# A change to a kernel

A Trainium2 kernel in raw Bass. Each change is traced through the code before it is run; then its result is given, and at the end why.

## The inputs

From the reference program:

~~~python
D_MODEL = 1024
BATCH = 1
SEQ = 256
DEPTH = 2
GRID_W = 64
CTX_LEN = 256
EPS = 1e-6
ROPE_THETA = 10000.0
Q_BLOCK = 128
FOURIER_WIDTH = D_MODEL // 4
FOURIER_GROUPS = 4
FOURIER_GROUP_DIM = FOURIER_WIDTH // FOURIER_GROUPS
DIFF_WIDTH = D_MODEL - FOURIER_WIDTH
DIFF_HEAD_DIM = 64
DIFF_V_DIM = 2 * DIFF_HEAD_DIM
DIFF_HEADS = DIFF_WIDTH // DIFF_V_DIM
IN_WIDTH_EVEN = 3 * DIFF_WIDTH + FOURIER_WIDTH
ATTN_SCALE = DIFF_HEAD_DIM ** -0.5
LAMBDA_STD = 0.1
CONV_WIDTH = 31
D_FF = -(-8 * D_MODEL // (3 * 256)) * 256
HEAD_DIM = 64
CONV_CH = 256
CONV_WIDTH_2 = 3
HGRN_HEADS = 4
HGRN_DK = 64
HGRN_DV = 64
HGRN_QK = HGRN_HEADS * HGRN_DK
HGRN_WIDTH = HGRN_HEADS * HGRN_DV
CHUNK = 64
FOX_HEADS = 8
FOX_WIDTH = FOX_HEADS * HEAD_DIM
MIX_WIDTH = CONV_CH + HGRN_WIDTH + FOX_WIDTH
MIX_IN_SIZES = (CONV_CH, CONV_CH, CONV_CH,
                HGRN_QK, HGRN_QK, HGRN_WIDTH, HGRN_WIDTH,
                FOX_WIDTH, FOX_WIDTH, FOX_WIDTH, FOX_HEADS)
D_FF_2 = 2816
def setup_inputs(seed=0):
    out = dict(first_inputs(seed))
    for name, value in second_inputs(seed + 1).items():
        if name != "x":
            out[name + "_2"] = value
    return out
def setup_inputs(seed=0):
    import zlib
    import numpy as np
    out = dict(_drawn_inputs(seed))
    spreads = {}
    factors = {'ev_lambda_q2': 8.0,
     'od_pw1_b': 6.774,
     'od_dw_b': 3.988,
     'od_ln_b': 5.133,
     'od_pw2_b': 3.319,
     'ffn1_norm_2': 3.728,
     'hgrn_out_gain_2': 7.802,
     'fox_q_gain_2': 8.0,
     'fox_k_gain_2': 8.0,
     'ffn2_norm_2': 5.632}
    for name, (base, spread) in spreads.items():
        noise = np.random.default_rng([zlib.crc32(name.encode()), seed]).standard_normal(out[name].shape)
        drawn = base * np.exp(spread * noise) if base else spread * noise
        out[name] = __import__('jax').numpy.asarray(drawn.astype(out[name].dtype))
    for name, factor in factors.items():
        out[name] = (out[name] * factor).astype(out[name].dtype)
    return out
~~~

## The kernel

This version passes the check below. Parts that the changes do not touch are left out, as marked.

~~~python
from contextlib import ExitStack
import numpy as np
import concourse.bass as bass
from concourse import mybir
F32 = mybir.dt.float32
F32R = mybir.dt.float32r
U8 = mybir.dt.uint8
ALU = mybir.AluOpType
ACT = mybir.ActivationFunctionType
AX = mybir.AxisListType
P = 128
D = 1024
KD = D // P
T = 2
S = T * P
FF = 2816
KF = FF // P
NC = KF // 2
# ... lines 19 to 79 left out
    def at(self, name, key=0):
        return self.sem(name), 1 if self.known is None else self.known[name, key]
def row_tiles(w):
    return w.rearrange("(k p) n -> p k n", p=P)
def weight_slabs(A):
    slabs, first, dense = [], {}, []
    up0 = 2 * len(COLS5) + len(DOWN0)
    down1 = up0 + 2 * NC
    up1 = down1 + NC
# ... lines 89 to 112 left out
    def down(name, w):
        first[name] = len(dense)
        for s in range(w.shape[0] // (2 * P)):
            down_slab(w, s)
# ... lines 117 to 121 left out
        add(parts)
    def ada(l, mod, s):
        first["ada", l, mod, s] = len(slabs)
        v, c0, k0 = row_tiles(A["ada_w"][l, :, :]), mod * D + s // 2 * CH, 4 * (s % 2)
        def parts(slot):
            d = slot[:, :].rearrange("p (k n) -> p k n", k=4)
            return [(d[:, 2 * h:2 * h + 2, :], v[:, k0 + 2 * h:k0 + 2 * h + 2, c0:c0 + CH]) for h in range(2)]
        add(parts, False)
    def chunks(name, n, wa, ca, wb, cb, width=HALF):
        first[name] = len(dense)
        for c in range(n):
            for half in range(2):
                up_slab(wa, ca + c * width, wb, cb + c * width, half)
    def in_slab(c, half):
        w, (a, b) = A["ev_w_in"][0, :, :], COLS5[c]
        up_slab(w, a, w, b, half)
    first["w_in"] = len(dense)
    for half in range(2):
        for mod in range(2):
            for s in range(2):
                ada(0, mod, 2 * half + s)
        for c in range(2):
            in_slab(c, half)
    for half in range(2):
        in_slab(2, half)
    w_out = A["ev_w_out"][0, :, :]
    first["down0"] = first["w_in"] + 10
    for c in (3, 4):
        for half in range(2):
            in_slab(c, half)
    ada(0, 4, 0)
    for half in range(2):
        ada(0, 4, 1 + half)
        down_slab(w_out, DOWN0[half])
    ada(0, 4, 3)
    for s in DOWN0[2:]:
        down_slab(w_out, s)
    chunks("up0", NC, A["ffn_w1"][0, :, :], 0, A["ffn_w3"][0, :, :], 0)
    down("down1", A["ffn_w2"][0, :, :])
    chunks("up1", 4, A["od_pw1_w"][0, :, :], 0, A["od_pw1_w"][0, :, :], D)
    down("down2", A["od_pw2_w"][0, :, :])
    chunks("up2", NC, A["ffn_w1"][1, :, :], 0, A["ffn_w3"][1, :, :], 0)
    down("down3", A["ffn_w2"][1, :, :])
    p = 3
    for l in range(2):
        for kind in ("ffn1", "mix", "ffn2"):
            if kind == "mix":
                w = A["w_mix_in_2"][l, :, :]
                first[f"up{p}"] = len(dense)
                for a, b in MIX_COLS:
                    for half in range(2):
                        up_slab(w, a, w, b, half)
                wide_slab(w, MIX_LAST)
                p += 1
                down(f"down{p}", A["w_mix_out_2"][l, :, :])
            else:
                w = A[f"{kind}_w_in_2"][l, :, :]
                chunks(f"up{p}", NC, w, 0, w, FF)
                p += 1
                down(f"down{p}", A[f"{kind}_w_out_2"][l, :, :])
    assert (first["up0"], first["down1"], first["up1"], first["up2"]) == (up0, down1, up1, up2)
    return slabs, first, dense
COLS5 = [(0, HALF), (512, 2304), (768, 1024), (1280, 1536), (1792, 2048)]
MIX_COLS = [(768, 1024), (1792, 2048), (2304, 2560), (0, 512), (2816, 3072), (256, 1280)]
MIX_LAST = 1536
DOWN0 = (3, 0, 1, 2)
_QUARTERS = iter([(l, m, s) for l, m in ((0, 5), (1, 0), (1, 1), (1, 3), (1, 4), (1, 2), (1, 5)) for s in range(4)])
FFN_ADA = {0: [[next(_QUARTERS) for _ in range(n)] for n in (1, 1, 1, 2, 1, 1, 2, 1, 1, 2, 1)]}
DOWN_ADA = [[next(_QUARTERS) for _ in range(n)] for n in (1, 1, 1, 1, 1, 1, 1, 1, 0, 0, 0)]
CONV_ADA = [[next(_QUARTERS) for _ in range(n)] for n in (0, 1, 1, 0)]
FFN_ADA[2] = [[next(_QUARTERS) for _ in range(n)] for n in (0, 1, 0, 1, 0, 1, 0, 1, 0, 0, 0)]
ADA_HALVES = [(l, m, h) for l, m in ((0, 2), (0, 3), (0, 5), (1, 0), (1, 1), (1, 3), (1, 4), (1, 2), (1, 5))
              for h in range(2)]
def halves_of(units):
    done = [(l, m, s // 2) for l, m, s in units if s % 2]
    return [u for u in done if u[1] in (2, 5)], [u for u in done if u[1] not in (2, 5)]
ADA = [(0, m) for m in range(6)] + [(1, m) for m in (0, 1, 3, 4, 2, 5)]
DOWNS = [(4, 0), (NC, 1), (4, 0), (NC, 1), (NC, None), (4, None), (NC, None), (NC, None), (4, None), (NC, None)]
SHIFTED = {0: (0, 2), 1: (1, 0), 2: (1, 2)}
FFN_GATE = {0: (0, 5), 2: (1, 5)}
# ... lines 202 to 208 stand in the diff
def background(jobs):
    def run():
        for g in jobs:
            yield from g
    it = run()
    def step(n=1):
        for _ in range(n):
            next(it, None)
    return step
def program(nc, A, out, known):
    ctx = ExitStack()
    with ctx:
        counts = Counts(nc, ctx, known)
        up, at = counts.up, counts.at
        used_bytes = [-(-nc.sbuf_base // 32) * 32]
        def tile_at(name, shape, offset, dt=F32):
            return nc.alloc_sbuf_tensor_at(name, list(shape), dt, offset=offset)
        def place(name, shape, dt=F32, bytes_=4):
            size = bytes_ * int(np.prod(shape[1:]))
            o = used_bytes[0]
            used_bytes[0] += -(-size // 32) * 32
            return tile_at(name, shape, o, dt)
        raw = [place(f"raw{r}", [P, SLAB]) for r in range(RAW)]
        hi = [place(f"hi{r}", [P, SLAB], F32R) for r in range(RING)]
        lo = [place(f"lo{r}", [P, SLAB], F32R) for r in range(RING)]
        X = place("X", [P, T, D])
        scr_at = used_bytes[0]
        XTh = place("XTh", [P, KD, S], F32R)
        XTl = place("XTl", [P, KD, S], F32R)
        tmp_at = used_bytes[0]
        XN = place("XN", [P, T, D])
        FULL = place("FULL", [P, KD, S])
        ht_at = used_bytes[0]
        HTh = place("HTh", [P, KF, S], F32R)
        HTl = place("HTl", [P, KF, S], F32R)
        BLK = tile_at("BLK", [P, KF, S], ht_at)
        HTR = tile_at("HTR", [P, KF, S], ht_at + 4 * KF * S)
        gate_at = used_bytes[0]
        GATE = place("GATE", [P, 2, D])
        used_bytes[0] = gate_at + 14592
        IDENT = place("IDENT", [P, P])
        COLS = place("COLS", [P, A["cols"].shape[1]])
        CS = place("CS", [P, KD, 32])
        MODS = place("MODS", [P, 2, 4, KD])
        MODC = place("MODC", [P, 2, KD])
        cst_at = used_bytes[0]
        used_bytes[0] += 5120
        row_at = used_bytes[0]
        SG = place("SG", [P, T, HALF])
        HID = place("HID", [P, T, HALF])
        ST = place("ST", [P, 64])
        SUM = place("SUM", [P, P + 2])
        SUBG = place("SUBG", [P, 8])
        TABLE = place("TABLE", [P, 1])
        LAM = place("LAM", [P, 8])
        SS = place("SS", [P, T, 8])
        INV2 = place("INV2", [P, 8])
        LN = place("LN", [P, T, 8])
        assert used_bytes[0] <= nc.sbuf_usable_end, used_bytes[0]
        bank = [ctx.enter_context(nc.psum_tensor(f"bank{b}", [P, 512], F32)) for b in range(8)]
        acc = [[bank[4 + 2 * t + n] for n in range(2)] for t in range(T)]
        tok = [slice(t * P, (t + 1) * P) for t in range(T)]
        ROW = tile_at("ROW", [P, D], gate_at + 8192)
        UROW = tile_at("UROW", [P, T, 2560], ht_at)
        P0 = [tile_at(f"P0_{j}", [P, 2 * S], ht_at + 2048 * j) for j in range(2)]
        P1 = [tile_at(f"P1_{j}", [P, 2 * S], ht_at + (4096, 10240)[j]) for j in range(2)]
        AT = [tile_at(f"AT_{j}", [P, 4, P], ht_at + 12288 + 2048 * j) for j in range(2)]
        CTXh = tile_at("CTXh", [P, KD, S], ht_at + 20480, F32R)
        CTXl = tile_at("CTXl", [P, KD, S], ht_at + 28672, F32R)
        OROW = tile_at("OROW", [P, T, DW], ht_at + 20480)
        ZT = tile_at("ZT", [P, 2, S], ht_at + 26624)
        WB = tile_at("WB", [P, 2, P], ht_at + 28672)
        OSQ = tile_at("OSQ", [P, P], ht_at + 29696)
        U1 = tile_at("U1", [P, 2, 2 * S], ht_at + 32768)
        OT = tile_at("OT", [P, 4, S], ht_at + 32768)
        CX = tile_at("CX", [P, T, D], ht_at + 36864)
        QT = tile_at("QT", [P, HEADS1, S], ht_at + 36864)
        ROPE = tile_at("ROPE", [P, T, 2, 32], ht_at + 43008)
        LQ = tile_at("LQ", [P, 4, HD], ht_at + 43520)
        KT = [tile_at(f"KT{i}", [P, 2, 2 * S], (gate_at + 4096, tmp_at + 12288, row_at)[i]) for i in range(3)]
# ... lines 289 to 358 left out
        def tensor_engine(pe):
# ... lines 360 to 677 left out
            def down(p, xh, xl, late, order=None, before=None, after=None, head=None):
                nslab, d = DOWNS[p][0], first[f"down{p}"]
# ... lines 680 to 699 left out
                for s in range(1 if p == 0 else 0, nslab - 3):
                    ready(d + s)
                    if before:
                        before(s)
# ... lines 704 to 712 left out
                    if after:
                        after(s)
                for s in range(nslab - 3, nslab):
                    ready(d + s)
                    if before:
                        before(s)
# ... lines 719 to 753 left out
                turn(p, 1)
                ready(d + 1)
                columns_ready(p, 0, 1)
                products(1, 0)
                columns_ready(p, 1, 0)
                products(0, 1).then_inc(*up("used", d))
                columns_ready(p, 1, 1)
                products(1, 1).then_inc(*up("used", d + 1))
            def first_chunks(p, between, after):
                d = first[f"up{p}"]
                def products(c, half, t):
                    r = (d + 2 * c + half) % RING
                    for k in range(4):
                        if (c, t, k) == (1, 0, 2):
                            pe.wait_ge(*at("lo", d + 2 * c + half))
                        kk = 4 * half + k
                        last = three(bank[2 * c + t][:, :], XTh[:, kk, tok[t]], XTl[:, kk, tok[t]],
                                     hi[r][:, k * CH:(k + 1) * CH], lo[r][:, k * CH:(k + 1) * CH], kk == 0, kk == KD - 1)
                    return last
                for c in range(2):
                    for half in range(2):
                        if c == 0:
                            ready(d + half)
                            columns_ready(p, 0, half)
                        else:
                            pe.wait_ge(*at("hi", d + 2 + half))
                            pe.wait_ge(*at("lo_first", d + 2 + half))
                        products(c, half, 0)
                        if (c, half) == (1, 0):
                            turn(p, 1)
                            after()
                for c in range(2):
                    if c == 0:
                        columns_ready(p, 1, 0)
                    products(c, 0, 1).then_inc(*up("used", d + 2 * c))
                    if c:
                        between()
                    else:
                        columns_ready(p, 1, 1)
                    products(c, 1, 1).then_inc(*up("used", d + 2 * c + 1))
            def x_groups(c):
                return [(bank[2 * (c % 2) + t], XTh, XTl, t) for t in range(T)]
            def ffn(p):
                f, d = FFNS[p], first[f"up{p}"]
                def turn_chunk(c, b):
                    pe.wait_ge(*at("hidden", (f, c, 1)))
                    if c:
                        pe.wait_ge(*at("ht_lo", (f, c - 1)))
                    for k in range(2):
                        for t in range(T):
                            last = pe.transpose(b[:, k * S + t * P:k * S + (t + 1) * P], HID[:, t, k * P:(k + 1) * P],
                                                IDENT[:, :])
                    last.then_inc(*up("hid_turned", (f, c)))
                def ada_sums(c):
                    gates, shifts = halves_of(FFN_ADA[p][c - 2])
                    for l, mod, h in gates:
                        pe.wait_ge(*(at("added", (p, 1)) if h else at("xt_lo", (p, 1, 1))))
                        half_gate(l, mod, h, bank[5 + h])
                    for l, mod, h in shifts:
                        pe.wait_ge(*at("added", (p, 1)))
                        half_turn(l, mod, h, bank[7])
                if normed_first(p):
                    first_chunks(p, (lambda: None) if p in MOVED else (lambda: turn_chunk(0, bank[4])), lambda: None)
                else:
                    first_chunk(p)
                for c in range(2 if normed_first(p) else 1, NC):
                    if c >= 2:
                        pe.wait_ge(*at("hidden", (f, c - 2, 1)))
                    half_chunk(d + 2 * c, 0, x_groups(c))
                    if p not in MOVED:
                        turn_chunk(c - 1, bank[4])
                    if p in SHIFTED:
                        ada_sums(c)
                    half_chunk(d + 2 * c + 1, 1, x_groups(c))
                def turn_bank_free():
                    pe.wait_ge(*at("ht_lo", (f, NC - 2)))
                def late():
                    turn_chunk(NC - 1, bank[2])
                def last_hidden(s):
                    if p in MOVED or s == NC - 1:
                        pe.wait_ge(*at("ht_hi", (f, s)))
                        pe.wait_ge(*at("ht_lo", (f, s)))
                def ada_in_down(s):
                    for l, mod, h in halves_of(FFN_ADA[0][NC - 2 + s] if s < 2 else DOWN_ADA[s - 2])[1]:
                        half_turn(l, mod, h, bank[1])
                if p in SHIFTED:
                    pe.wait_ge(*at("gate_full", (*FFN_GATE[p], 1)))
# ... lines 841 to 847 stand in the diff
            def before_w_out(s):
                pe.wait_ge(*at("o_hi", DOWN0[s]))
                pe.wait_ge(*at("o_lo", DOWN0[s]))
            def last_pair():
                pe.wait_ge(*at("diff_out", N - 1))
                turn_pair(2, bank[3])
            down(0, XTh, XTl, last_pair, DOWN0, before_w_out)
            ffn(0)
            def forward(c):
                pe.wait_ge(*at("conv_const", 1))
                for o in range(T):
                    for kt in range(T):
                        pe.wait_ge(*at("gated", (c, kt)))
                        if c and kt == 0:
                            pe.wait_ge(*at("conv_zi", c - 1))
                        for cs in range(2):
                            last = pe.matmul(bank[4 + cs][0:FREQ, o * HALF:(o + 1) * HALF], FWD[:, kt, o, cs, :],
                                             UR[:, kt, c * HALF:(c + 1) * HALF], start=(kt == 0), stop=(kt == T - 1))
                last.then_inc(*up("conv_freq", c))
            def inverse(c):
                pe.wait_ge(*at("conv_zr", c))
                pe.wait_ge(*at("conv_in", 3))
                if c:
                    pe.wait_ge(*at("conv_row", (c - 1, 1)))
                pe.matmul(bank[6][:, :], INV[0:FREQ + 1, 0, :], ZR[0:FREQ + 1, c, :, :].rearrange("p o n -> p (o n)"),
                          start=True, stop=False)
                pe.wait_ge(*at("conv_zi", c))
                pe.matmul(bank[6][:, :], INV[0:FREQ, 1, :], ZI[c % 2][0:FREQ, :, :].rearrange("p o n -> p (o n)"),
                          start=False, stop=True).then_inc(*up("conv_rows", c))
            d = first["up1"]
            def taps():
                pe.wait_ge(*at("tap_in", 4))
                for cs in range(2):
                    for q in range(4):
                        rows = slice(32 * q, 32 * q + TAPS)
                        last = pe.matmul(bank[4 + q][0:FREQ, cs * HALF:(cs + 1) * HALF], TAPD[rows, cs, :], TAPW[rows, :],
                                         start=True, stop=True, tile_position=(32 * q, 0))
                last.then_inc(*up("tap_freq"))
            first_chunks(1, taps, lambda: None)
            for c in range(1, 4):
                if c == 1:
                    pe.wait_ge(*at("tap_row", 3))
                    forward(0)
                    continue
                pe.wait_ge(*at("biased", (c - 2, 1, 1)))
                half_chunk(d + 2 * c, 0, x_groups(c))
                inverse(c - 2)
                forward(c - 1)
                half_chunk(d + 2 * c + 1, 1, x_groups(c))
            def inverse_last():
                last = ((1, 0, ZR[0:FREQ + 1, 3, :, :], at("conv_zr", 3)), (0, 1, ZP[1][0:FREQ, :, :], at("conv_part", (3, 0))),
                        (0, 0, ZP[0][0:FREQ, :, :], at("conv_part", (3, 1))), (0, 1, ZI[1][0:FREQ, :, :], at("conv_zi", 3)))
                pe.wait_ge(*at("conv_row", (2, 1)))
                for n, (row, part, src, made) in enumerate(last):
                    pe.wait_ge(*made)
                    m = pe.matmul(bank[6][:, :], INV[0:FREQ + row, part, :], src.rearrange("p o n -> p (o n)"), start=(n == 0),
                                  stop=(n == 3))
                m.then_inc(*up("conv_rows", 3))
            def forward_last():
                pe.wait_ge(*at("conv_zi", 2))
                for cs in range(2):
                    for o in range(T):
                        for kt in range(T):
                            pe.wait_ge(*at("gated", (3, kt)))
                            last = pe.matmul(bank[4 + cs][0:FREQ, o * HALF:(o + 1) * HALF], FWD[:, kt, o, cs, :],
                                             UR[:, kt, 3 * HALF:4 * HALF], start=(kt == 0), stop=(kt == T - 1))
                    last.then_inc(*up("conv_freq", (3, cs)))
            def ln_block(k, b, half):
                for t in range(T):
                    pe.wait_ge(*at("ln_normed", (t, k // 4)))
                    last = pe.transpose(b[:, half * S + t * P:half * S + (t + 1) * P], CV[:, t, k * P:(k + 1) * P], IDENT[:, :])
                return last
            def ln_pair(i, b):
                ln_block(2 * i, b, 0)
                ln_block(2 * i + 1, b, 1).then_inc(*up("ln_turned", i))
            inverse(2)
            half_gate(1, 2, 0, bank[7])
            forward_last()
            inverse_last()
            half_gate(1, 2, 1, bank[5], 3)
# ... lines 928 to 943 left out
            down(2, XTh, XTl, None, before=before_pw2, head=last_pairs)
# ... lines 945 to 1047 left out
            def mix(p):
# ... lines 1049 to 1116 left out
                e, sums = first[f"down{p + 1}"], sums_of(p + 1)
# ... lines 1118 to 1172 left out
        def scalar_engine(act):
# ... lines 1174 to 1381 left out
            def down(p, late, after=None):
                nslab, d = DOWNS[p][0], first[f"down{p}"]
                if p < 9:
                    table(ACT.Sqrt, (p, "sqrt"))
                for s in range(nslab - 3):
                    if late is not None and s == 0:
                        late()
                    split(d + s + RING)
                    if after:
                        after(s)
                rows(p, 0)
                if two_first(p):
                    split(d + nslab - 3 + RING)
                if p < 9:
                    turn(p, 0)
                if not two_first(p):
                    split(d + nslab - 3 + RING)
                split(d + nslab - 2 + RING)
                if two_first(p):
                    split(d + nslab - 1 + RING)
                rows(p, 1)
# ... lines 1403 to 1416 left out
            def ffn(p):
                f, d = FFNS[p], first[f"up{p}"]
                def turn_chunk(c, b):
                    act.wait_ge(*at("hid_turned", (f, c)))
                    act.activation(HTh[:, 2 * c:2 * c + 2, :], b[:, :].rearrange("p (k s) -> p k s", k=2),
                                   ACT.Copy).then_inc(*up("ht_hi", (f, c)))
                def moved_high(c):
                    n = next(i for i, batch in enumerate(BATCHES) if c in batch)
                    act.wait_ge(*at("ht_moved", (f, n, 3, 3)))
                    act.activation(HTh[:, 2 * c:2 * c + 2, :], HTR[:, 2 * c:2 * c + 2, :], ACT.Copy).then_inc(*up("ht_hi", (f, c)))
                for c in range(NC):
# ... lines 1428 to 1438 left out
                    else:
                        split(d + 2 * c + RING)
                        if p not in MOVED:
                            turn_chunk(c - 1, bank[4])
                        for n in SPLIT_UP.get(c, ()) if p in MOVED else ():
                            moved_high(n)
                    act.wait_ge(*at("used", d + 2 * c + 1))
                    for t in range(T):
                        if c and p in MOVED:
                            act.wait_ge(*at("hidden", (f, c - 1, t)))
# ... lines 1449 to 1454 left out
                def late():
                    turn_chunk(NC - 1, bank[2])
# ... lines 1457 to 1459 left out
                if p in MOVED:
                    down(p + 1, None, moved_in_down)
                else:
                    down(p + 1, late)
            down(0, None)
# ... lines 1465 to 1525 left out
            down(2, None)
# ... lines 1527 to 1567 left out
            def mix(p):
# ... lines 1569 to 1667 left out
                down(p + 1, None)
# ... lines 1669 to 1672 left out
        def vector_engine(dve):
# ... lines 1674 to 1706 left out
            def ada_quarter(l, mod, s):
# ... lines 1708 to 1711 left out
                if s % 2 == 0:
# ... lines 1713 to 1717 left out
                    else:
                        before = ADA_HALVES[i - 2]
                        dve.wait_ge(*at("gate_sum" if before[1] in (2, 5) else "ada_turned", before))
# ... lines 1721 to 2012 left out
            def residual(p, t):
# ... lines 2014 to 2022 left out
                else:
                    dve.wait_ge(*at("used", first[f"down{p}"] + DOWNS[p][0] - 1))
                for n in range(2):
                    if (p, t, n) == (9, 1, 1):
                        last.then_inc(*up("left_added"))
                        dve.wait_ge(*at("used", first["down9"] + NC - 1))
                    cols = slice(n * 512, n * 512 + 512)
                    src = sums_of(p)[t][n][:, :]
                    if gate is None:
                        half = 0.5 if DOWNS[p][0] == NC else 1.0
# ... lines 2033 to 2071 left out
            def down(p, late, after=None):
                nslab, d = DOWNS[p][0], first[f"down{p}"]
                for s in range(nslab - 3):
                    if late is not None and s == 0:
                        late()
                    split(d + s + RING)
                    if after:
                        after(s)
                rows(p, 0)
                if p in SHIFTED:
                    split(d + nslab - 3 + RING)
                if p < 9:
                    turn(p, 0)
                if p - 1 in MIXES:
                    rows(p, 1)
                    split(d + nslab - 3 + RING)
                elif two_first(p):
                    if p not in SHIFTED:
                        split(d + nslab - 3 + RING)
                    rows(p, 1)
                    split_second(d + nslab - 1 + RING)
                else:
                    split(d + nslab - 3 + RING)
                    rows(p, 1)
            def first_chunk(p):
                d = first[f"up{p}"]
                turn(p, 1)
                if not two_first(p):
                    split(d - 2 + RING)
                    split(d - 1 + RING)
                if p not in SHIFTED:
                    dve.wait_ge(*at("std2", p))
                    dve.reciprocal(ST[:, 0:T], ST[:, 0:T]).then_inc(*up("rstd2", p))
                split(d + RING)
            def ffn(p, during=None):
                f, d = FFNS[p], first[f"up{p}"]
                def turn_chunk(c, b):
                    src = b[:, :].rearrange("p (k s) -> p k s", k=2)
                    low("ht_lo", (f, c), HTl[:, 2 * c:2 * c + 2, :], src, HTh[:, 2 * c:2 * c + 2, :], at("ht_hi", (f, c)))
                def moved_low(c):
                    ks = slice(2 * c, 2 * c + 2)
                    low("ht_lo", (f, c), HTl[:, ks, :], HTR[:, ks, :], HTh[:, ks, :], at("ht_hi", (f, c)))
                def block_turn(c):
                    dve.wait_ge(*at("hidden", (f, c, 1)))
                    dve.transpose(BLK[:, 2 * c:2 * c + 2, :].rearrange("p k (t n) -> p k t n", t=T),
                                  HID[:, :, :].rearrange("p t (k n) -> p k t n", k=2)).then_inc(*up("ht_blocks", (f, c)))
                def ffn_mods(c):
                    gates, shifts = halves_of(FFN_ADA[p][c - 2])
                    for l, mod, h in gates:
                        half_gate(l, mod, h, bank[5 + h])
                    for l, mod, h in shifts:
                        half_mods(l, mod, h, bank[7])
                for c in range(NC):
                    if c == 0:
                        first_chunk(p)
                        if p not in SHIFTED:
                            dve.wait_ge(*at("rstd2", p))
                    else:
                        split(d + 2 * c + RING)
                        if p not in MOVED:
                            turn_chunk(c - 1, bank[4])
                        for n in SPLIT_UP.get(c, ()) if p in MOVED else ():
                            moved_low(n)
                        if p in SHIFTED and c >= 2:
                            ffn_mods(c)
                    for t in range(T):
                        b = bank[2 * (c % 2) + t]
                        dve.wait_ge(*at("gated_ffn", (f, c, t)))
                        if c and p in MOVED:
                            dve.wait_ge(*at("ht_blocks", (f, c - 1)))
                        if p in SHIFTED:
                            last = dve.tensor_tensor(HID[:, t, :], SG[:, t, :], b[:, HALF:CH], ALU.mult)
                        else:
                            last = dve.scalar_tensor_tensor(out=HID[:, t, :], in0=b[:, HALF:CH], scalar=ST[:, t:t + 1],
                                                            in1=SG[:, t, :], op0=ALU.mult, op1=ALU.mult)
                        last.then_inc(*up("hidden", (f, c, t)))
                    if p in MOVED:
                        block_turn(c)
                    split(d + 2 * c + 1 + RING)
                    if p in SHIFTED:
                        for unit in FFN_ADA[p][c]:
                            ada_quarter(*unit)
                if during is not None:
                    during()
                def late():
                    turn_chunk(NC - 1, bank[2])
                def ada_in_down(s):
                    for l, mod, h in halves_of(FFN_ADA[0][NC - 2 + s] if s < 2 else DOWN_ADA[s - 2])[1]:
                        half_mods(l, mod, h, bank[1])
                    for unit in DOWN_ADA[s]:
                        ada_quarter(*unit)
# ... lines 2163 to 2168 stand in the diff
                    down(p + 1, late, ada_in_down if p == 0 else None)
            down(0, None)
            ffn(0)
            def multiply_last():
                c = 3
                cos, sin = (bank[4 + n][0:FREQ, :].rearrange("p (o n) -> p o n", o=T) for n in range(2))
                wc, ws = (WH[0:FREQ, n, c * HALF:(c + 1) * HALF].unsqueeze(1).broadcast_to([FREQ, T, HALF]) for n in range(2))
                dve.wait_ge(*at("conv_freq", (c, 0)))
                dve.wait_ge(*at("conv_zi", c - 1))
                dve.wait_ge(*at("conv_rows", c - 2))
                dve.tensor_tensor(ZR[0:FREQ, c, :, :], cos, wc, ALU.mult).then_inc(*up("conv_zr", c))
                dve.scalar_tensor_tensor(out=ZP[1][0:FREQ, :, :], in0=cos, scalar=-1.0, in1=ws, op0=ALU.mult,
                                         op1=ALU.mult).then_inc(*up("conv_part", (c, 0)))
                dve.wait_ge(*at("conv_freq", (c, 1)))
                dve.tensor_tensor(ZP[0][0:FREQ, :, :], sin, ws, ALU.mult).then_inc(*up("conv_part", (c, 1)))
                dve.tensor_tensor(ZI[c % 2][0:FREQ, :, :], sin, wc, ALU.mult).then_inc(*up("conv_zi", c))
            def multiply(c):
                cos, sin = (bank[4 + n][0:FREQ, :].rearrange("p (o n) -> p o n", o=T) for n in range(2))
                wc, ws = (WH[0:FREQ, n, c * HALF:(c + 1) * HALF].unsqueeze(1).broadcast_to([FREQ, T, HALF]) for n in range(2))
                zr, zi, p0, p1 = ZR[0:FREQ, c, :, :], ZI[c % 2][0:FREQ, :, :], ZP[0][0:FREQ, :, :], ZP[1][0:FREQ, :, :]
                dve.wait_ge(*at("tap_row", 3))
                dve.wait_ge(*at("conv_freq", c))
                if c >= 1:
                    dve.wait_ge(*at("conv_zi", c - 1))
                if c >= 2:
                    dve.wait_ge(*at("conv_rows", c - 2))
                dve.tensor_tensor(zr, cos, wc, ALU.mult)
                dve.tensor_tensor(p0, sin, ws, ALU.mult).then_inc(*up("conv_part", (c, 0)))
                dve.wait_ge(*at("conv_part", (c, 0)))
                dve.tensor_tensor(zr, zr, p0, ALU.add).then_inc(*up("conv_zr", c))
                dve.tensor_tensor(zi, sin, wc, ALU.mult)
                dve.tensor_tensor(p1, cos, ws, ALU.mult).then_inc(*up("conv_part", (c, 1)))
                dve.wait_ge(*at("conv_part", (c, 1)))
                dve.tensor_tensor(zi, zi, p1, ALU.subtract).then_inc(*up("conv_zi", c))
            d = first["up1"]
            def gate(c):
                dve.wait_ge(*at("used", d + 2 * c + 1))
                if c:
                    dve.wait_ge(*at("gated", (c - 1, 1)))
                cs, gs = slice(c * HALF, (c + 1) * HALF), slice(D + c * HALF, D + (c + 1) * HALF)
                for t in range(T):
                    b = bank[2 * (c % 2) + t]
                    dve.tensor_tensor(SG[:, t, :], b[:, HALF:CH], B1[:, gs], ALU.add).then_inc(*up("biased", (c, t, 0)))
                    dve.tensor_tensor(HID[:, t, :], b[:, 0:HALF], B1[:, cs], ALU.add).then_inc(*up("biased", (c, t, 1)))
                for t in range(T):
                    dve.wait_ge(*at("sigmoid", (c, t)))
                    dve.wait_ge(*at("biased", (c, t, 1)))
                    dve.tensor_tensor(UR[:, t, cs], HID[:, t, :], SG[:, t, :], ALU.mult).then_inc(*up("gated", (c, t)))
            first_chunk(1)
            dve.wait_ge(*at("conv_in", 3))
            gate(0)
            gate(1)
            multiply(0)
            split(d + 1 + RING)
            split(d + 2 + RING)
            for unit in CONV_ADA[1]:
                ada_quarter(*unit)
            multiply(1)
            split(d + 3 + RING)
            gate(2)
            split(d + 4 + RING)
            for unit in CONV_ADA[2]:
                ada_quarter(*unit)
            multiply(2)
            gate(3)
            split(d + 5 + RING)
            dve.wait_ge(*at("conv_row", (2, 1)))
            dve.tensor_reduce(LN[:, :, 4:5], LN[:, :, 0:3], AX.X, ALU.add).then_inc(*up("ln_sum", "three"))
            dve.wait_ge(*at("ln_sum", "three"))
            dve.tensor_scalar(SS[:, :, 0:1], LN[:, :, 4:5], -1.0 / (3 * HALF), None, ALU.mult).then_inc(*up("ln_mean", "three"))
            multiply_last()
            split(d + 6 + RING)
            dve.wait_ge(*at("conv_row", (3, 1)))
            dve.tensor_reduce(LN[:, :, 4:5], LN[:, :, 0:4], AX.X, ALU.add).then_inc(*up("ln_sum", "all"))
            dve.wait_ge(*at("ln_sum", "all"))
            dve.tensor_scalar(LN[:, :, 5:6], LN[:, :, 4:5], -1.0 / D, None, ALU.mult).then_inc(*up("ln_mean", "all"))
            dve.wait_ge(*at("ln_mean", "all"))
            dve.tensor_tensor(SS[:, :, 1:2], LN[:, :, 5:6], SS[:, :, 0:1], ALU.subtract).then_inc(*up("ln_mean", "moved"))
            dve.wait_ge(*at("ln_mean", "moved"))
            dve.scalar_tensor_tensor(out=SS[:, :, 2:3], in0=SS[:, :, 1:2], scalar=-float(D), in1=SS[:, :, 1:2], op0=ALU.mult,
# ... lines 2249 to 2278 left out
            down(2, gate_here)
# ... lines 2280 to 2380 left out
            def mix(p):
# ... lines 2382 to 2524 left out
                down(p + 1, None)
# ... lines 2526 to 2529 left out
        def gpsimd_engine(pool):
# ... lines 2531 to 2545 left out
            def move_blocks(p):
                f = FFNS[p]
                for n, batch in enumerate(BATCHES if p in MOVED else ()):
# ... lines 2549 to 2734 left out
~~~

## The check

Each version is built for the chip and then run in the instruction-level simulator with its race detector on. The run must end, and the outputs must be finite and agree with the reference within bounds. A version can fail by a data race, a semaphore race, a deadlock, NaN or inf, wrong values, a read of memory that it has not written, or a refusal by the build. The simulator fills memory that was never written with NaN and refuses most reads of bytes that still belong to an earlier tile.

## Change 1, to the kernel above

~~~diff
--- before.py
+++ after.py
@@ -202,7 +202,7 @@
 FFNS = {0: 0, 2: 1, 3: 2, 5: 3, 6: 4, 8: 5}
 MIXES = {4: 0, 7: 1}
 BATCHES = ((0, 1, 2), (3, 4, 5), (6, 7, 8), (9, 10))
-MOVED = (2, 3, 5, 6, 8)
+MOVED = (0, 2, 3, 5, 6, 8)
 SPLIT_UP = {5: (0, 1), 6: (2,), 8: (3, 4), 9: (5,), 10: (6,)}
 SPLIT_DOWN = {0: (7,), 1: (8,), 4: (9, 10)}
 GAINS = {3: "ffn1_0", 4: "mix2_0", 5: "ffn2_0", 6: "ffn1_1", 7: "mix2_1", 8: "ffn2_1"}
@@ -841,7 +841,7 @@
                 if p == 0:
                     pe.wait_ge(*at("mods", (1, 1, 0, "full")))
                 if p in MOVED:
-                    down(p + 1, HTh, HTl, None, before=last_hidden)
+                    down(p + 1, HTh, HTl, None, before=last_hidden, after=ada_in_down if p == 0 else None)
                 else:
                     down(p + 1, HTh, HTl, late, before=last_hidden, after=ada_in_down if p == 0 else None,
                          head=turn_bank_free)
@@ -2163,6 +2163,8 @@
                 def moved_in_down(s):
                     for n in SPLIT_DOWN.get(s, ()):
                         moved_low(n)
+                    if p == 0:
+                        ada_in_down(s)
                 if p in MOVED:
                     down(p + 1, None, moved_in_down)
                 else:
~~~

### Trace

1. Hunk 1 adds 0 to `MOVED`. For f=0 this replaces the PE transposes (`turn_chunk`, banks 4 and 2, `hid_turned`) with `block_turn` into BLK, block moves into HTR, and `moved_high`/`moved_low`. PE's `down(1)` now takes the `MOVED` call, with no `late` and no `head`, and hunk 2 keeps `after=ada_in_down` there. Hunk 3 makes DVE's `moved_in_down` also run `ada_in_down(s)` when p is 0, touching `half_mods` in bank[1] and `ada_quarter`.

2. Who moves the blocks? `moved_high` waits on `ht_moved (f, n, 3, 3)`. `move_blocks(p)` loops over `BATCHES if p in MOVED else ()`. That conditional makes sense only if the function is also called for a p outside `MOVED`, and ffn 0 was the only such one. The call itself is left out. Nothing printed shows a missing producer.

3. Are all chunks split? `SPLIT_UP` gives 5:(0,1), 6:(2), 8:(3,4), 9:(5), 10:(6). `SPLIT_DOWN` gives 0:(7), 1:(8), 4:(9,10). This covers 0 to 10 once each. `down(1)` has nslab 11, so `after(s)` runs for s=0..7, which includes 4. PE's `last_hidden(s)` waits for `ht_hi` and `ht_lo` of s. Chunk 7 is produced in DVE's s=0 step, behind `split(d+0+RING)`, which needs slab d+0 consumed. PE consumes slab 0 after waiting only for chunk 0. Chunks 9 and 10 come after s=4, while PE needs them at s=9 and s=10. No cycle appears.

4. Is HID overwritten early? DVE waits `ht_blocks (f, c-1)` before writing HID at chunk c, and `block_turn(c)` waits `hidden (f, c, 1)`. Both the reuse and the read are ordered. For f=0, BLK begins at ht_at and HTR at ht_at+22528, the same places as HTh and HTl.

5. Does dropping `turn_bank_free` expose bank 4? Bank 4 is no longer a target of `turn_chunk` in ffn(0). The retained waits on `gate_full (0,5,1)` and `mods (1,1,0,"full")` cover the ada sums in banks 5 to 7.

6. Which waits left with `late`? PE's `late` was `turn_chunk(NC-1, bank[2])`, whose first line is `pe.wait_ge(*at("hidden", (f, c, 1)))` with c=10. After the change PE has no printed wait on `hidden (0, 10, 1)`. `x_groups(10)` uses `bank[2*(10%2)+t]`, which is bank 0 and bank 1. Bank 1 holds the t=1 sums of chunk 10. ACT makes SG from the chunk before `gated_ffn`, and DVE reads `b[:, HALF:CH]` of bank 1 for HID.

7. Does anything write bank 1 soon after? `ada_in_down(0)` takes `halves_of(FFN_ADA[0][9])[1]`. The counts (1,1,1,2,1,1,2,1,1,2,1) give index 7=(1,1,1), 8=(1,1,2), 9=(1,1,3),(1,3,0). The odd quarter (1,1,3) completes half (1,1,1), so PE issues `half_turn(1, 1, 1, bank[1])` in `after(0)`.

8. Is that write held behind the chunk 10 reads? Quarter (1,1,3) runs on DVE after `hidden (0,9,*)`, before chunk 10's multiply, so its completion says nothing about chunk 10. `last_hidden(0)` waits for chunk 0's halves, made at c=5. `mods (1,1,0,"full")` belongs to `ffn_mods(9)`. The `xt`, `added` and gate waits are older still.

9. Could `ready(d+0)` order it? down1's slab 0 is up0+22. With RING 4 it is split at c=9, before that chunk's HID; with RING 3, after chunk 9's HID. Either comes before chunk 10's multiply. RING itself is in left-out lines, but the ring's SBUF cost (8 KiB per buffer, if CH is 512) makes a depth near these likely. The bodies of `half_turn` and `down` are left out too; nothing printed adds a wait on `hidden (0,10,1)`.

10. Does time save it? PE issues slab 0's products before `after(0)`, so the values may survive, but no semaphore orders the bank 1 write with the ACT and DVE reads. The PSUM page of the Trainium skill states that TensorE writing a bank and quadrant that ScalarE or VectorE reads must be guarded by a semaphore. By contrast, half (1,3,0) at s=1 follows quarter (1,3,1), issued after chunk 10's HID, so it is ordered.

11. Weighing: the chunk coverage, HID reuse and the slab order close on printed lines. What stays open is bank 1, where the removed `late` took the only printed PE wait for chunk 10's readers. The forecast is a data race in PSUM between `half_turn(1, 1, 1, bank[1])` and chunk 10's t=1 reads. The main uncertainty is a wait in the left-out bodies.

Verdict before the run: it fails with a data race (chance of passing: 30 in 100).

### Result

The version failed with a data race.

~~~text
PsumBankConflict: PSUM bank conflict (core 0): Activation READ(bank1) and the earlier PE WRITE(bank1) both use PSUM bank 1, partitions 0-31, and nothing orders them: the earlier instruction is PE instruction #1358 and engine Activation is only synchronized with PE instructions through #1330.
Prior Instruction I-1825 :  PE Matmult out=[dt.float32@bank1_set+384:[[512, 128], [1, 128]]] in=[dt.float32@IDENT_72_set:[[128, 128], [1, 128]], dt.float32@ROW_87_set+896:[[1024, 128], [1, 128]]] start_tensor_calc=True stop_tensor_calc=True is_transpose=True tile_size=(128, 128) tile_position=(0, 0)  update:S[ada_turned]++1
Current Instruction I-9339 : ACT Activation wait:S[hidden]>=20 out=[dt.float32@SG_77_set+256:[[512, 128], [1, 256]]] in=[dt.float32@bank1_set:[[512, 128], [1, 256]], 0, 1, 0] func=ActivationFunctionType.Silu  update:S[gated_ffn]++1
~~~

## Trying a fix

Steps 6 to 8 found it: I-1825, PE's `half_turn(1, 1, 1, bank[1])`, reads `ROW` from 896; I-9339, ACT's chunk 10, t=1, waits for `hidden` 20, (0, 9, 1). Hunk 1, by adding 0 to `MOVED`, dropped `late`'s wait. `ada_in_down` must wait for (0, 10, 1), after both readers; no other printed caller turns there.

~~~diff
--- before.py
+++ after.py
@@ -835,4 +835,5 @@
                         pe.wait_ge(*at("ht_lo", (f, s)))
                 def ada_in_down(s):
+                    pe.wait_ge(*at("hidden", (f, NC - 1, 1)))
                     for l, mod, h in halves_of(FFN_ADA[0][NC - 2 + s] if s < 2 else DOWN_ADA[s - 2])[1]:
                         half_turn(l, mod, h, bank[1])
~~~

`hidden` (0, 10, 1) is raised by the DVE instruction that reads bank 1 after `gated_ffn` (0, 10, 1), so the wait orders both readers before the transpose. PE has already issued chunk 10 and slab 0 of `down(1)`, which DVE needs to get there, so no cycle appears. The risk is a second fault in the left-out lines: the place of the block moves in their queue, or a later user of the `BLK` and `HTR` bytes. Chance of passing: 77 in 100.

The patched version passed the check.

The run confirms that the added wait orders chunk 10's readers; the patched version was not run on a chip. The patch cures the fault and keeps the whole change. PE now stands behind those reads from the start of `after(0)`, so the later slabs of `down(1)` are held with the first turn; the waits at later s add no order. The forecast's "slab 0 of `down(1)`, which DVE needs to get there" is false: DVE's chunk 10 needs slabs up to up0+21, and slab 0 is up0+22.

## Why change 1 failed

The deciding rule, in the message and on the Trainium skill's PSUM page, is that two engines' accesses to one bank and quadrant need a semaphore between them. Before the change, the first wait of `turn_chunk(NC - 1, bank[2])` supplied it; its place in PE's `down` is left out.

That page reports status 1004 and wrong reads even at disjoint columns. The write at 384 also overlaps DVE's columns 256 to 511, so a chip could be harmed, depending on timing (not run).

The trace in hindsight. The forecast was right, and the deciding steps 6 to 8 hold: the removed `late`, half (1,1,1) aimed at bank 1 in `after(0)`, and no wait there tied to chunk 10.

Step 9 rested on a guessed `RING` and on the unseen bodies of `half_turn` and `down`. The result settles that none of them orders the pair. Step 2 rested on an unseen call of `move_blocks`; the pass of the patched version settles it. Step 10 left open that timing might keep the values; in the failing run the PE write came before the ACT read.

To carry over. When a change drops a callback such as `late`, list the waits inside it and find which later writes on that engine relied on them, here a transpose reusing a PSUM bank that ACT and DVE still read.
